# A change to a kernel

A Trainium2 kernel in raw Bass. Each change is traced through the code before it is run; then its result is given, and at the end why.

## The inputs

From the reference program:

~~~python
D_MODEL = 1024
BATCH = 1
SEQ = 1024
DEPTH = 1
DEC_BATCH = 8
DEC_SEQ = 1
PAST_LEN = 1024
PAGE_SIZE = 128
HEAD_DIM = 64
A_HEADS = 8
A_KV_HEADS = 4
A_GROUP = A_HEADS // A_KV_HEADS
D_ATTN = A_HEADS * HEAD_DIM
IDX_HEADS = 8
IDX_DIM = 64
TOPK_MAX = 256
Q_BLOCK = 128
N_BUCKETS = 32
MAX_DISTANCE = 128
H_HEADS = 8
H_KEY = 64
H_VAL = 64
D_HKEY = H_HEADS * H_KEY
D_HGRN = H_HEADS * H_VAL
HG_CHUNK = 64
D_MIX = D_ATTN + D_HGRN
EPS = 1e-6
SPLIT_WIDTHS = (D_ATTN, A_KV_HEADS * HEAD_DIM, A_KV_HEADS * HEAD_DIM, D_ATTN,
                IDX_HEADS * IDX_DIM, IDX_HEADS, IDX_DIM,
                D_HKEY, D_HKEY, D_HGRN, D_HGRN)
D_IN = sum(SPLIT_WIDTHS)
kernel_name = 'hymba_dsa_hgrn2_step'
F32 = jnp.float32
_drawn_inputs = setup_inputs
def setup_inputs(seed: int = 0) -> dict:
    key = jax.random.key(seed)
    ks = jax.random.split(key, 16)
    n_pages = PAST_LEN // PAGE_SIZE
    n_pool = (DEC_BATCH * n_pages * 5) // 4
    nrm = jax.random.normal
    page_table = jax.random.permutation(ks[0], n_pool)[:DEC_BATCH * n_pages]
    page_table = page_table.reshape(DEC_BATCH, n_pages).astype(jnp.int32)
    return {
        'x_prompt': nrm(ks[1], (BATCH, SEQ, D_MODEL), F32),
        'x_sample': nrm(ks[2], (DEC_BATCH, DEC_SEQ, D_MODEL), F32),
        'cache_k': nrm(ks[3], (DEPTH, n_pool, PAGE_SIZE, A_KV_HEADS, HEAD_DIM), F32),
        'cache_v': nrm(ks[4], (DEPTH, n_pool, PAGE_SIZE, A_KV_HEADS, HEAD_DIM), F32),
        'cache_ik': nrm(ks[5], (DEPTH, n_pool, PAGE_SIZE, IDX_DIM), F32),
        'state_hgrn': 0.5 * nrm(ks[6], (DEPTH, DEC_BATCH, H_HEADS, H_KEY, H_VAL), F32),
        'page_table': page_table,
        'rel_bias': 0.5 * nrm(ks[7], (N_BUCKETS, A_HEADS), F32),
        'ln_g': 1.0 + 0.1 * nrm(ks[8], (DEPTH, D_MODEL), F32),
        'w_in': nrm(ks[9], (DEPTH, D_MODEL, D_IN), F32) * D_MODEL ** -0.5,
        'q_norm_g': 1.0 + 0.1 * nrm(ks[10], (DEPTH, HEAD_DIM), F32),
        'k_norm_g': 1.0 + 0.1 * nrm(ks[11], (DEPTH, HEAD_DIM), F32),
        'hgrn_lb': nrm(ks[12], (DEPTH + 1, D_HKEY), F32),
        'hgrn_norm_g': 1.0 + 0.1 * nrm(ks[13], (DEPTH, H_VAL), F32),
        'w_out': nrm(ks[14], (DEPTH, D_MIX, D_MODEL), F32) * D_MIX ** -0.5,
    }
def setup_inputs(seed=0):
    import zlib
    import numpy as np
    out = dict(_drawn_inputs(seed))
    spreads = {}
    factors = {'rel_bias': 3.125, 'q_norm_g': 8.0}
    for name, (base, spread) in spreads.items():
        noise = np.random.default_rng([zlib.crc32(name.encode()), seed]).standard_normal(out[name].shape)
        drawn = base * np.exp(spread * noise) if base else spread * noise
        out[name] = __import__('jax').numpy.asarray(drawn.astype(out[name].dtype))
    for name, factor in factors.items():
        out[name] = (out[name] * factor).astype(out[name].dtype)
    return out
~~~

## The kernel

This version passes the check below. Parts that the changes do not touch are left out, as marked.

~~~python
import numpy as np
import concourse.bass as bass
from concourse import mybir
from contextlib import ExitStack
F32 = mybir.dt.float32
F32R = mybir.dt.float32r
BF16 = mybir.dt.bfloat16
F16 = mybir.dt.float16
I32 = mybir.dt.int32
ACT = mybir.ActivationFunctionType
ALU = mybir.AluOpType
AX = mybir.AxisListType
P = 128
D = 1024
KC = D // P
T = 1024
NT = T // P
SB = 8
TT = T + SB
# ... lines 20 to 25 left out
SUB = 32
# ... lines 27 to 31 left out
UW = 256
# ... lines 33 to 41 left out
def rows(i):
    return P if i < NT else SB
CHUNKS = [(0, 384), (384, 384), (768, 264)]
UNITS = [("ix", 0), ("iq", 0), ("iq", 1), ("gh", 0), ("hg", 0), ("hv", 0), ("hv", 1),
# ... lines 46 to 49 left out
NUO = D // UW
UIX = UNITS.index(("ix", 0))
XW = IH + HD
# ... lines 53 to 59 left out
MIX_AT = [35, 37, 39, 42, 45, 48, 53, 59]
MIX_ROWS_AT = [33, 33, 38, 41, 44, 47, 52, 57]
OUT_AT = [41, 43, 45, 47, 49, 51, 52, 54, 55, 58, 62]
# ... lines 63 to 70 stand in the diff
        return [(x, "T", b, c) for x, b, c in FRONT]
    if u == 1 or u == NU - 1:
        return []
# ... lines 74 to 82 left out
    return [(u, "N", i, 0) for i in range(NT + 1)]
JOB0 = [0]
for _u in range(NU + NUO):
# ... lines 86 to 97 stand in the diff
QUERIES_AT = JOB0[LAST] + 15
ROWS_AT = JOB0[LAST - 2]
BUILD_AT = {JOB0[LAST] + q: i for q, i in ((4, 0), (6, 1), (8, 2), (10, 3), (12, 4), (14, 5), (16, 6), (17, 7))}
BANK = [n % 4 if n < JOB0[LAST] else (n - JOB0[LAST]) % 2 for n in range(JOB0[NU])]
PREV = [max([m for m in range(n) if BANK[m] == BANK[n]], default=-1) for n in range(JOB0[NU])]
# ... lines 103 to 112 left out
CHUNK0 = [JOB0[u + 2] + 4 for u in HGU]
# ... lines 114 to 122 left out
def hymba_step(nc, x_prompt, x_sample, w_main, w_ix, cache_kt, cache_v, cache_ikt, state, pages,
# ... lines 124 to 126 left out
    with ExitStack() as ctx:
        cur = [16512]
# ... lines 129 to 132 left out
        def sb(name, shape, dt=F32):
            off = cur[0]
            cur[0] += (size(shape, dt) + 31) // 32 * 32
            assert cur[0] <= 229344, (name, cur[0])
            return at(name, shape, dt, off)
        def over(start, *parts):
            out = []
            for name, shape, dt in parts:
                out.append(at(name, shape, dt, start))
                start += (size(shape, dt) + 31) // 32 * 32
            out.append(start)
            return out
        def sem(name):
            return ctx.enter_context(nc.semaphore(name))
        def ge(eng, s, v):
            if v > 0:
                eng.wait_ge(s, v)
        IDN = sb("ident", [P])
# ... lines 151 to 155 left out
        STAT = sb("x_stats", [4, NT + 1])
        LG = sb("ln_gain", [KC])
# ... lines 158 to 174 left out
        SQK = sb("qk_square_sums", [3, NT + 1, 12])
        SHO = sb("ho_square_sums", [3, NT, 8])
        DE = sb("chunk_decay", [2, NT])
# ... lines 178 to 198 left out
        XR0 = cur[0]
        XH = sb("xT_high", [KC, TT], F32R)
        XL = sb("xT_low", [KC, TT], F32R)
        QS, KA, KB, _ = over(XR0, ("qT_stack", [AH, TT], F32R), ("kT_high", [KVH, TT], F32R),
                             ("kT_low", [KVH, TT], F32R))
        WR = sb("w_raw", [2, 4, UW])
        W0 = cur[0]
        VP = [over(W0 + o, (f"page_values_{x}", [NPG, UW], F32))[0]
              for x, o in enumerate((-8192, 0, 16384, 8192, 24576))]
        WH = sb("w_high", [2, KC, UW], F32R)
        WL = sb("w_low", [2, KC, UW], F32R)
        S0T, VBT, QHP, _e = over(W0 + 8192, ("state_in", [SB, NG, HD], F32), ("v_spread", [SB, NG, HD], F32),
                                 ("hq_padded", [SB * NG, BR], F32))
        assert _e <= cur[0]
        S0 = cur[0]
        SC = sb("scores", [SCW])
        SCS = sb("scores_sample", [PAST + 32])
        R0_ = cur[0]
        RB = sb("relu", [2, T])
        XB, _e = over(S0, ("x_rows", [6, D], F32))
        assert _e <= cur[0]
        MSK, = over(S0, ("mask", [SCW], BF16))[:1]
        HOR, HGR, HOSM, _e = over(S0 + SCW * 2, ("ho_in", [2, 512], F32), ("hgate_in", [2, 512], F32),
                                  ("ho_sample", [HD], F32))
        assert _e <= S0 + SCW * 4
        QR, KR, _ = over(S0 + SCW * 2, ("q_rows", [2, 512], F32), ("k_rows", [2, KVH, 2, HD], F32))
        SQ, _ = over(S0 + SCW * 2, ("square", [512], F32))
        XRS, YST, _ = over(S0 + SCW * 4, ("x_res", [2, UW], F32), ("y_rows", [2, UW], F32))
        MSKS, _e = over(S0 + SCW * 4, ("mask_sample", [PAST + 16], BF16))
        assert _e <= R0_, (_e, R0_)
        PTP, _e = over(S0 + SCW * 4, ("prob_T", [NPG, BR], F32))
        assert _e <= R0_, (_e, R0_)
        FB, QB, _ = over(R0_, ("decay_log", [T], F32), ("hq", [T], F32))
        PSM, _ = over(cur[0], ("prob_sample", [PAST + 4], F32))
        JK0 = cur[0]
        JK = sb("flag", [PAST + 8], F16)
        CU = sb("flag_count", [PAST + 8], F16)
        QRS, KRS, _e = over(JK0, ("q_rows_sample", [512], F32), ("k_rows_sample", [KVH, 2, HD], F32))
        assert _e <= cur[0]
        IKT2, _ = over(S0 + SCW * 4, ("index_keys_T2", [PAST], F32))
        JA, _ = over(JK0, ("square_junk", [D], BF16))
        AGR, _ = over(JK0, ("agate_in", [2, 512], F32))
        I0 = cur[0]
# ... lines 242 to 247 stand in the diff
        HV, HK, QI, ATB, HO, _e = over(I0, ("hv", [NT + 1, 512], F32), ("hk", [T], F32), ("q_decayed", [T], F32),
                               ("intra", [2, 2, P], F32), ("ho_rows", [NT, P], F32))
        QD, _ = over(_e - NT * P * 4, ("q_decayed_ref", [T], F32))
        assert _e <= cur[0], (_e, cur[0])
        OSM, _ = over(I0, ("out_by_head", [SB, UW], F32))
        AO, PB, _e = over(I0, ("attn_out", [NT + 1, 512], F32), ("prob", [3, T], F32))
        KP = [over(o, (f"page_keys_{x}", [2, 512], F32))[0]
              for x, o in enumerate((W0 - 8192, W0 - 4096, W0, W0 + 4096, S0 + SCW * 2, S0 + SCW * 2 + 4096))]
        QPD, JKS, CUS, _ = over(I0, ("q_padded", [2, SB, 32], F32), ("flag_sample", [PAST + 8], F16),
                                ("flag_count_sample", [PAST + 8], F16))
        assert _e <= cur[0]
        TRF, ANT, _ = over(cur[0], ("causal_add_f", [P], F32), ("antidiagonal", [P], F32))
# ... lines 260 to 266 stand in the diff
        KT = sb("k_ref", [NT * SUB * 10])
        KTN = sb("k_rows_h", [2, P])
        INM = sb("intra_mask", [2, P])
        ST_OFF = cur[0]
# ... lines 271 to 273 left out
        IXT, IKN, _e = over(H0, ("ix_T", [TT], F32), ("ik_rows", [NT + 1, HD], F32))
        IKT, _e = over(_e, ("index_keys_T", [3, PAST], F32))
        assert _e <= H0 + 8192 + 10240 + 1024
        IQP, _ = over(ST_OFF + 2048, ("iq_padded", [4, BR], F32))
        RSM, _e = over(H0, ("relu_sample", [PAST + 1], F32))
        BRAW, = over(R0_, ("bias_raw", [AH, NEAR], F32))[:1]
        BL, = over(R0_, ("bias_low", [AH, NEAR], F32R))[:1]
        VT, BH, PT0, PT1, _e = over(H0, ("values_T", [NT, UW], F32), ("bias_high", [AH, NEAR], F32R),
                                    ("pT_0", [NT, P], F32), ("pT_1", [NT, P], F32))
        assert _e <= cur[0], (_e, cur[0])
        PTS = [PT0, PT1, PT2]
        PSA = ctx.enter_context(nc.psum_tensor("psum", [P, 8 * 512], F32))
        def ps(bank, n=512, r=P, r0=0, o=0):
            return PSA[r0:r, bank * 512 + o:bank * 512 + o + n]
        d_q = nc.dram_tensor("q_spill", [TT, 512], F32).ap()
        d_k = nc.dram_tensor("k_spill", [TT, UW], F32).ap()
# ... lines 290 to 309 left out
        OH, REL, _ = over(ST_OFF, ("bucket_of_distance", [UL], F32), ("rel_bias", [AH], F32))
        def row0(i):
            return min(i, NT) * P
# ... lines 313 to 347 left out
        def inverse_root(eng, link, out, x, tmp, done=None):
            link(eng.tensor_scalar(out.bitcast(I32), x.bitcast(I32), -0.5, 1597463007.0, ALU.mult, ALU.add))
            for n in range(3):
                link(eng.tensor_tensor(tmp, out, out, ALU.mult))
                link(eng.tensor_tensor(tmp, tmp, x, ALU.mult))
                link(eng.tensor_scalar(tmp, tmp, -0.5, 1.5, ALU.mult, ALU.add))
                last = eng.tensor_tensor(out, out, tmp, ALU.mult)
                if n < 2 or done is None:
# ... lines 356 to 368 stand in the diff
            ref = b4[:, :, SUB // 2 - 1]
            for x in range(4):
# ... lines 371 to 394 left out
            last.then_inc(s["k_decayed_ready"], 1)
        def split_half(gp, u, h):
# ... lines 397 to 403 stand in the diff
            for h in range(2):
                split_half(gp, u, h)
        def load_rows(sp, i):
# ... lines 407 to 415 left out
            sp.dma_start(KR[:, sl, :, 0, :], d_k[row0(i):row0(i) + P, :].rearrange("t (h d) -> t h d", d=HD))\
                .then_inc(s[f"qk_rows_in{sl}"], 16)
            sp.dma_start(QR[:, sl, :], d_q[row0(i):row0(i) + P, :]).then_inc(s[f"qk_rows_in{sl}"], 16)
# ... lines 419 to 428 left out
        def load_key_pages(eng, numbers, n):
            first, x = n // SB * 4, n % 6
            if n < 2:
                eng.wait_ge(s["weights_low_ready"], 2 * NU)
            elif n < 4:
                eng.wait_ge(s["job_done"], JOB0[NU])
# ... lines 435 to 571 left out
        def gp_tail(gp, link, numbers):
            def roots(t):
                x, out, tmp = (t[:, k, :, :].rearrange("p i h -> p (i h)") for k in (0, 1, 2))
# ... lines 575 to 654 left out
        def act_query_tile(act, i):
# ... lines 656 to 658 left out
            act.activation(QS[HD:P, 1:AH:2, c], hi, ACT.Copy).then_inc(s["q_high_ready"], 1)
        def act_sample_queries(act):
            act.wait_ge(s["sample_q_transposed"], 1)
            act.wait_ge(s["sample_q_cleared"], 1)
            for kv2 in range(2):
                for g in range(2):
                    dst = bass.AP(QPD, kv2 * HD * 512 + 2 * kv2 + g, [[512, HD], [256 + 4, 2], [4 * 32, 2], [32 + 8, 4]])
                    src = ps(6, 32, (g + 1) * HD, g * HD)\
# ... lines 667 to 669 left out
        def act_bias(act):
            act.wait_ge(s["bias_in"], 16)
            act.wait_ge(s["intra_products_ready"], NT * NG)
            act.activation(BH[:, :, :], BRAW[:, :, :], ACT.Copy).then_inc(s["bias_high_ready"], 1)
        def mix_high(act, x):
            i = ORDER[x]
            for h in (1, 0):
                if h == 0 and i < NT:
                    act.wait_ge(s["mix_gated"], x + 1 - (x > ORDER.index(NT)))
                    src = AO[:, i, :]
                else:
                    act.wait_ge(s["mix_transposed"], 2 * x + h + 1)
                    src = ps(5 + h)
                src = src.rearrange("p (k t) -> p k t", t=P)[:, :, 0:rows(i)]
                act.activation(XH[:, 4 * h:4 * h + 4, row0(i):row0(i) + rows(i)], src, ACT.Copy)\
                    .then_inc(s["mix_high_ready"], 1)
        def act_tail(act, link, high_w):
            def sample(kind, b):
                if kind == "hgrn":
                    act.wait_ge(s["sample_hgrn_ready"], 1)
                    act.activation(ps(6, HD, BR, o=320), ps(6, HD, BR, o=256), ACT.Square, accum_out=MN[0:BR, 0:1])
                    act.activation(HOSM[0:BR, :], ps(6, HD, BR, o=256), ACT.Copy).then_inc(s["sample_hgrn_copied"], 1)
# ... lines 692 to 789 left out
        def dve_rows(dve, link, chain):
            dve.wait_ge(s["job_copied"], JOB0[UNITS.index(("q", 1)) + 1])
            x, out, tmp = (SQK[:, k, :, :].rearrange("p i h -> p (i h)") for k in (0, 1, 2))
# ... lines 793 to 808 left out
        def dve_tail(dve, link):
# ... lines 810 to 822 left out
            def mix_low(x):
                i = ORDER[x]
                c = slice(row0(i), row0(i) + rows(i))
                for n, h in enumerate((1, 0)):
                    dve.wait_ge(s["mix_high_ready"], 2 * x + n + 1)
                    src = AO[:, i, :] if h == 0 and i < NT else ps(5 + h)
                    src = src.rearrange("p (k t) -> p k t", t=P)[:, :, 0:rows(i)]
# ... lines 830 to 945 left out
        def pe_build(pe, i):
            pe.wait_ge(s["qk_normed"], i + 1)
            if i == 0:
                pe.wait_ge(s["job_copied"], JOB0[LAST])
# ... lines 950 to 963 left out
        def pe_tail(pe):
            def scores(m):
                t, h = tile(m), m % AH
                w = P * (t + 1)
                if m == 0:
                    pe.wait_ge(s["job_copied"], JOB0[NU])
# ... lines 970 to 1013 left out
            def mix(x):
# ... lines 1015 to 1020 left out
                for h in range(2):
                    ge(pe, s["mix_low_ready"], 2 * x)
                    for k in range(4):
                        rows_ = HOR[0:r, x % 2, :] if h else AO[0:r, i, :] if i == NT else AGR[0:r, x % 2, :]
                        src = rows_[:, k * P:(k + 1) * P]
                        last = pe.transpose(ps(5 + h, r, o=k * P), src, IDN[0:r, 0:r])
                    last.then_inc(s["mix_transposed"], 1)
            def out(y):
                v, x = OUTS[y]
                sl, i = (NU + v) % 2, ORDER[x]
                if x == 0:
                    pe.wait_ge(s["weights_low_ready"], 2 * (NU + v) + 2)
# ... lines 1033 to 1042 left out
            def sample(kind, b):
# ... lines 1044 to 1097 left out
                elif kind == "values":
                    pair, half = b // 2, b % 2
                    if half == 0:
                        for x in (2 * pair, 2 * pair + 1):
                            pe.wait_ge(s[f"pages_in{x % 6}"], KEY_PAGES[x % 6] + 128 * (x // 6 + 1))
                        ge(pe, s["sample_out_copied"], pair)
# ... lines 1104 to 1106 left out
                    out_ = [ps(6, UW, 32 * x + AH, 32 * x, pair % 2 * UW) for x in range(2)]
# ... lines 1108 to 1141 left out
        def _(sp):
            def load_x(g):
                for i in range(3 * g, 3 * g + 3):
                    sp.dma_start(x_buf(i)[0:rows(i)], x_rows(i)).then_inc(s[f"x_in{i}"], 16)
            load_x(0)
# ... lines 1147 to 1155 stand in the diff
            for dst, src in ((PT_[0:1, :], pages), (LBR[:, :, :], lbs), (BITF[:, :], c_bits),
                             (QG[:, :], q_g), (KG[:, :], k_g), (HNG[:, :], hn_g),
                             (E8[0:8, :], c_e8[0]), (E8H[0:8, :], c_e8[1]), (OH[0:32, :], c_oh), (REL[0:32, :], rel),
                             (INM[:, :, :], c_masks[:, 0:256]),
                             (HM[0:BR, :], c_masks[0:BR, 656:674]), (TRF[:, :], c_masks[:, 400:528]), (ANT[:, :], c_masks[:, 528:656])):
                sp.dma_start(dst, src).then_inc(s["const_in"], 16)
            load_weights(sp, 2)
            load_weights(sp, 3)
# ... lines 1164 to 1169 left out
            load_weights(sp, 4)
            staged = 0
            for u in range(3, NU):
                kind, a = UNITS[u]
                late = LATE if (u == 3 or u - 2 in HGU) and u < LAST else -1
                if u + 2 < NU and late < 0:
                    load_weights(sp, u + 2)
# ... lines 1177 to 1179 left out
                for q, (v, form, i, c) in enumerate(jobs(u)):
                    n = JOB0[u] + q
                    kind, a = UNITS[v]
                    if q == late and u + 2 < NU:
                        load_weights(sp, u + 2)
# ... lines 1185 to 1189 left out
                    if kind in STAGED:
                        ge(sp, s["job_copied"], n + 1)
# ... lines 1192 to 1195 left out
                        else:
                            dst = dst[row0(i):row0(i) + rows(i), a * UW:(a + 1) * UW]
                        sp.dma_start(dst, STG[0:rows(i), staged % 4, :]).then_inc(s[f"rows_out{staged % 4}"], 16)
                        staged += 1
                if kind == "hv":
                    ge(sp, s["job_copied"], JOB0[u + 1])
                    for hh in range(2):
                        src = HV[0:SB, NT, a * UW:(a + 1) * UW].rearrange("b (j h v) -> b h j v", h=2, v=HD)
                        sp.dma_start(d_hv.ap()[hh, :, 2 * a:2 * a + 2, :], src[:, hh]).then_inc(s["hv_out"], 16)
                if u - 3 in HGU[:NG - 1]:
                    j = HGU.index(u - 3)
                    ge(sp, s["chunk_output_copied"], NT * (j + 1))
# ... lines 1208 to 1211 left out
        def _(gp):
            chain = [0]
            def link(ins):
                chain[0] += 1
                ins.then_inc(s["gp_chain"], 1)
                gp.wait_ge(s["gp_chain"], chain[0])
# ... lines 1218 to 1221 left out
            def prep(j):
                if j < NG - 1:
                    gp.wait_ge(s["decay_sums_ready"], j + 1)
                    ge(gp, s["chunk_output_ready"], NT * j)
                    ge(gp, s["state_updated"], NT * j)
                    ge(gp, s["ho_out"], 16 * j)
# ... lines 1228 to 1244 left out
            def chunk(kind, j, c):
# ... lines 1246 to 1254 left out
            def load_index_keys(bp):
                if bp == 3:
                    gp.wait_ge(s["x_transposed"], 2 * KC)
                for g in range(NPG):
                    ge(gp, s[f"index_pages_in{bp}"], 16 * g)
# ... lines 1260 to 1263 left out
                        .then_inc(s[f"index_pages_in{bp}"], 16)
            gp.wait_ge(s["init_gp"], 3)
# ... lines 1266 to 1272 stand in the diff
            link(gp.tensor_scalar(PGX[:, :], PGX[:, :], float(HD), 0.0, ALU.mult, ALU.add))
            link(gp.tensor_tensor(PGX[:, :], PGX[:, :], ROWN[:, :], ALU.add))
# ... lines 1275 to 1284 left out
            for u in range(2, NU):
# ... lines 1286 to 1307 left out
                for n in range(JOB0[u], JOB0[u + 1]):
                    for event in EVENTS.get(n, ()):
                        chunk(*event)
                    if n == JOB0[LAST] + 8:
                        load_key_pages(gp, numbers, 1)
                    if u in HGU[1:] and n - JOB0[u] in (1, 3):
                        split_half(gp, u + 1, (n - JOB0[u]) // 2)
            gp_tail(gp, link, numbers)
        @block.scalar
        def _(act):
            chain = [0]
            def link(ins):
                chain[0] += 1
                ins.then_inc(s["act_chain"], 1)
                act.wait_ge(s["act_chain"], chain[0])
            def squares(i):
                r = rows(i)
                act.wait_ge(s[f"x_in{i}"], 16)
# ... lines 1326 to 1336 stand in the diff
                if u == 2:
                    act.wait_ge(s["job_done"], IX_JOBS)
                elif NU > u > 2:
                    act.wait_ge(s["job_done"], JOB0[u - 1])
                elif u == NU:
                    act.wait_ge(s["sample_values_done"], SB)
                elif u == NU + 1:
                    act.wait_ge(s["sample_values_done"], SB)
                    act.wait_ge(s["sample_attn_out"], 16 * KVH)
                elif u > NU + 1:
# ... lines 1347 to 1353 stand in the diff
                c = slice(j, j + 1)
                act.activation(KSS[:, j, :], FS[:, j, :], ACT.Identity, scale=NOML[:, c], bias=OML[:, c])
                act.activation(FS[:, j, :], FS[:, j, :], ACT.Identity, scale=OML[:, c], bias=LB[:, c])
                act.activation(HK[:, :], FB[:, :], ACT.Identity, scale=NOML[:, c], bias=OML[:, c])
                act.activation(FB[:, :], FB[:, :], ACT.Ln, scale=OML[:, c], bias=LB[:, c]).then_inc(s["decay_logs_ready"], 1)
# ... lines 1359 to 1368 left out
            def prep_heads(j):
                act.wait_ge(s["q_decayed_ready"], j + 1)
                for hh in range(2):
                    r = slice(hh * HD, hh * HD + HD)
                    last = act.activation(QT[r, hh, :], QD[r, :], ACT.Copy)
                last.then_inc(s["q_by_head_ready"], 1)
            def chunk(kind, j, c):
                n = NT * j + c
                if kind == "intra":
                    act.wait_ge(s["intra_products_ready"], n + 1)
                    ge(act, s["chunk_output_ready"], n - 1)
                    src = ps(6 + n % 2, 256).rearrange("p (i h t) -> p i h t", h=2, t=SUB)
                    for i in range(NSUB):
                        w = SUB * (i + 1)
                        act.activation(ATB[0:w, n % 2, :, i * SUB:(i + 1) * SUB], src[0:w, i], ACT.Copy)
                    act.activation(KTN[:, n % 2, :], ps(6 + n % 2, P, o=256), ACT.Copy).then_inc(s["intra_copied"], 1)
                elif kind == "keys":
                    act.wait_ge(s["state_part_ready"], n + 1)
                    ge(act, s["state_updated"], n - 1)
                    for hh in range(2):
                        r, o = slice(hh * HD, (hh + 1) * HD), hh * HD
                        last = act.activation(TMP[r, n % 2, o:o + HD], ps(5, HD, o + HD, o, o), ACT.Copy,
                                              scale=DE[r, 1, c:c + 1])
                    last.then_inc(s["state_part_decayed"], 1)
                else:
                    act.wait_ge(s["chunk_output_ready"], n + 1)
                    if c == 0:
                        ge(act, s["ho_out"], 16 * j)
                    if c == 0:
                        act.wait_ge(s["q_by_head_ready"], j + 1)
                    for hh in range(2):
                        act.activation(ps(4, HD, o=P + hh * HD), ps(4, HD, o=hh * HD), ACT.Square, scale=HD ** -0.5,
                                       accum_out=SHO[:, 0, c, 2 * j + hh:2 * j + hh + 1])
                    act.activation(HO[:, c, :], ps(4, P), ACT.Copy, scale=HD ** -0.5).then_inc(s["chunk_output_copied"], 1)
            staged = [0]
            def evac(unit, q):
# ... lines 1405 to 1410 left out
                if kind == "iq":
                    t0, cw = CHUNKS[c]
# ... lines 1413 to 1425 left out
                elif kind == "ix":
                    t0, cw = CHUNKS[c]
# ... lines 1428 to 1431 left out
                elif kind == "hg":
                    t0, cw = CHUNKS[c]
                    hi = min(T - t0, cw)
# ... lines 1435 to 1439 left out
                    last = act.activation(dst[:, t0:t0 + hi], ps(bank, hi), fn)
                    if c == 2:
                        last = act.activation(samp[:, a, :], ps(bank, SB, o=hi), fn)
                elif kind == "hv":
                    last = act.activation(HV[0:r, i, a * UW:(a + 1) * UW], ps(bank, UW, r), ACT.Copy)
                elif kind in STAGED:
                    g = staged[0]
                    ge(act, s[f"rows_out{g % 4}"], 16 * (g // 4))
                    last = act.activation(STG[0:r, g % 4, :], ps(bank, UW, r),
                                          ACT.Silu if kind in ("gh", "ga") else ACT.Copy)
                    if kind in ("q", "k"):
                        h0 = AH if kind == "k" else a * 4
                        for h in range(4):
                            last = act.activation(ps(bank, HD, r, o=UW + h * HD), ps(bank, HD, r, o=h * HD), ACT.Square,
# ... lines 1454 to 1456 left out
            def index_rows():
                act.wait_ge(s["job_copied"], IX_JOBS)
                act.activation(IKNEW[0:HD, :], IXT[0:HD, T:TT:2], ACT.Copy)
                act.activation(IKNEW[HD:P, :], IXT[0:HD, T + 1:TT:2], ACT.Copy).then_inc(s["new_index_keys_ready"], 1)
                for g, (lo, hi) in enumerate(((0, 5), (5, NT), (NT, NT + 1))):
                    act.wait_ge(s["index_rows_transposed"], min(g, 1) + 1)
                    r = rows(lo)
                    src = ps(6 + min(g, 1), 512, r)[:, (lo - 5 * min(g, 1)) * XW:(hi - 5 * min(g, 1)) * XW]\
                        .rearrange("p (i n) -> p i n", n=XW)
                    act.activation(IW[0:r, lo:hi, :], src[:, :, HD:XW], ACT.Copy, scale=float(IH ** -0.5 * HD ** -0.5))
                    act.activation(IKN[0:r, lo:hi, :], src[:, :, 0:HD], ACT.Copy).then_inc(s["index_rows_copied"], 1)
                act.wait_ge(s["bias_table_ready"], 1)
                act.activation(UT[0:AH, :], ps(4, UL, AH), ACT.Copy, scale=8.0).then_inc(s["bias_table_copied"], 1)
            def index_relu(m):
# ... lines 1471 to 1473 left out
                ge(act, s["index_scores_added"], m - 1)
                act.activation(RB[:, m % 2, 0:w], ps(4 + 2 * (m % 2), w), ACT.Relu).then_inc(s["index_relu_ready"], 1)
            def lower_bounds():
                act.wait_ge(s["init_dve"], 2)
                link(act.activation(LB[:, :], OML[:, :], ACT.Sigmoid))
                link(act.activation(OML[:, :], OML[:, :], ACT.Sigmoid, scale=-1.0))
                link(act.activation(NOML[:, :], OML[:, :], ACT.Copy, scale=-1.0))
            act.wait_ge(s["init_dve"], 1)
            act.activation(RI[:, 0, 0:1], CNT[:, 0:1], ACT.Square)
# ... lines 1483 to 1494 stand in the diff
                    high_w(u + 1)
                if u == HGU[0]:
# ... lines 1497 to 1508 stand in the diff
                    for m in ITEMS_AT.get(n, ()):
                        index_relu(m)
                    if n == SAMPLE_AT:
# ... lines 1512 to 1526 left out
                    for event in EVENTS.get(n, ()):
                        chunk(*event)
                    if n == BIAS_AT:
                        act_bias(act)
                    if n in BUILD_AT:
                        act_query_tile(act, BUILD_AT[n])
                        if n == JOB0[NU] - 1:
                            act.activation(RI[:, 0, 0:1], IDN[:, 0:1], ACT.Exp)
                    if n == QUERIES_AT:
                        act_sample_queries(act)
            act_tail(act, link, high_w)
        @block.vector
        def _(dve):
            chain = [0]
            def link(ins):
                chain[0] += 1
                ins.then_inc(s["dve_chain"], 1)
                dve.wait_ge(s["dve_chain"], chain[0])
            dve.memset(STAT[:, 0, :], 1.0)
# ... lines 1546 to 1550 left out
            def x_roots(g):
                c = slice(3 * g, 3 * g + 3)
                dve.wait_ge(s["x_squares_ready"], 3 * g + 3)
                x, y, tmp = STAT[:, 1, c], STAT[:, 3, c], STAT[:, 2, c]
                link(dve.tensor_scalar(x, STAT[:, 0, c], 1.0 / D, EPS, ALU.mult, ALU.add))
                link(dve.tensor_scalar(y.bitcast(I32), x.bitcast(I32), -0.5, 1597463007.0, ALU.mult, ALU.add))
# ... lines 1557 to 1575 stand in the diff
                dve.tensor_copy(BITI[:, :], BITF[:, :])
                dve.wait_ge(s["init_gp"], 4)
                number = CBI[:, SROUNDS:SROUNDS + 1]
# ... lines 1579 to 1584 left out
            def low_index(n, u, i, c):
                t0, cw = CHUNKS[c]
                dve.wait_ge(s["job_copied"], n + 1)
                if u == UIX:
                    hi = min(T - t0, cw)
                    for stack in (IB[0:HD, t0:t0 + hi], IA[HD:P, t0:t0 + hi]):
                        last = dve.tensor_tensor(stack, ps(BANK[n], hi, HD), f(IA[0:HD, t0:t0 + hi]), ALU.subtract)
                else:
                    lo, hi = max(2 * P - t0, 0), min(T - t0, cw)
                    j = 2 * UNITS[u][1] + i
                    dst = slice(t0 + lo - 2 * P, t0 + hi - 2 * P)
# ... lines 1596 to 1654 left out
            def masks():
                link(dve.tensor_tensor(CAND[:, 0:6], U[:, 0:6], XM[:, 0:6], ALU.bitwise_xor))
                count(lambda k: CAND[:, k:k + 1].bitcast(F32), ALU.is_gt, chain[0])
                chain[0] += 6
                link(dve.tensor_scalar(NEED[:, 0:6], CNT[:, 0:6], -1.0, float(TOPK), ALU.mult, ALU.add))
# ... lines 1660 to 1681 stand in the diff
                        if m == 0:
                            index_weights()
                        add_scores(m)
# ... lines 1685 to 1708 left out
            dve_tail(dve, link)
        @block.tensor
# ... lines 1711 to 1723 stand in the diff
                bank = 6 + n % 2
                v = HV[:, c, j * P:(j + 1) * P]
                if kind == "intra":
# ... lines 1727 to 1729 left out
                    ge(pe, s["intra_copied"], n - 1)
# ... lines 1731 to 1737 left out
                    pe.transpose(ps(bank, P, o=256), KT[:, o + c * P:o + (c + 1) * P], IDN[:, :]).then_inc(s["intra_products_ready"], 1)
                elif kind == "keys":
                    pe.wait_ge(s["intra_copied"], n + 1)
                    ge(pe, s["state_part_decayed"], n)
                    pe.matmul(ps(5, P), KTN[:, n % 2, :], v, start=True, stop=True).then_inc(s["state_part_ready"], 1)
                else:
                    ge(pe, s["state_updated"], n)
                    ge(pe, s["chunk_output_copied"], n)
# ... lines 1746 to 1755 left out
            def index_item(m):
# ... lines 1757 to 1764 left out
                ge(pe, s["index_relu_ready"], m - 1)
# ... lines 1766 to 1771 left out
            def index_rows():
                pe.wait_ge(s["job_copied"], IX_JOBS)
                pe.wait_ge(s["x_low_ready"], KC * 3)
                for g, (lo, hi) in enumerate(((0, 5), (5, NT + 1))):
                    for i in range(lo, hi):
                        last = pe.transpose(ps(6 + g, XW, rows(i), o=(i - lo) * XW), IXT[0:XW, row0(i):row0(i) + rows(i)],
                                            IDN[0:XW, 0:XW])
# ... lines 1779 to 1799 left out
            def unit(group):
                begun = set()
                for q, (u, form, i, c) in enumerate(jobs(group)):
                    w, sl = width(u), u % 2
                    n = JOB0[group] + q
                    m = PREV[n]
                    if u not in begun:
                        begun.add(u)
                        pe.wait_ge(s["weights_low_ready"], 2 * u + 2)
                    if m >= 0:
# ... lines 1810 to 1821 stand in the diff
                        for x, ww in ((XH, WH), (XL, WH), (XH, WL)):
                            first, final = k == 0 and x is XH and ww is WH, k == KC - 1 and ww is WL
                            if form == "T":
                                t0, cw = CHUNKS[c]
                                m_ = XW if u == UIX else P
                                last = pe.matmul(ps(BANK[n], cw, m_), ww[:, sl, k, i * P:i * P + m_], x[:, k, t0:t0 + cw],
                                                 start=first, stop=final)
# ... lines 1829 to 1837 stand in the diff
                        sample_index()
                    if n == SAMPLE_SUM_AT:
                        sample_index_sum()
                    for event in EVENTS.get(n, ()):
                        chunk(*event)
# ... lines 1843 to 1846 left out
            transpose_x(0, range(KC))
# ... lines 1848 to 1852 left out
def _columns():
# ... lines 1854 to 1856 left out
    for kind, a in UNITS:
# ... lines 1858 to 1861 left out
        else:
            out.append([(part[kind] + a * UW, UW)])
# ... lines 1864 to 1930 left out
~~~

## The check

Each version is built for the chip and then run in the instruction-level simulator with its race detector on. The run must end, and the outputs must be finite and agree with the reference within bounds. A version can fail by a data race, a semaphore race, a deadlock, NaN or inf, wrong values, a read of memory that it has not written, or a refusal by the build. The simulator fills memory that was never written with NaN and refuses most reads of bytes that still belong to an earlier tile.

## Change 1, to the kernel above

~~~diff
--- before.py
+++ after.py
@@ -63,8 +63,11 @@
 HIGH_AT = {37: 0, 45: 1}
 def width(u):
     return XW if u == UIX else UW
-FRONT = [(0, 0, 0), (1, 0, 0), (1, 1, 0), (0, 0, 1), (0, 0, 2), (1, 0, 1), (1, 1, 1), (1, 0, 2), (1, 1, 2)]
-IX_JOBS = 5
+FRONT = [(x, b, c) for c in range(3) for x, b in ((0, 0), (1, 0), (1, 1))]
+IX_JOBS = 7
+X_AT = {(2, 3): (1, range(4)), (2, 7): (1, range(4, 8)), (4, 7): (2, range(4)), (5, 3): (2, range(4, 8))}
+def x_bank(c, k):
+    return (4, 5, 6, 7, 1, 2, 3, 4)[k] if c == 0 else 4 + k % 4
 def jobs(u):
     kind = UNITS[u][0] if u < NU else "out"
     if u == 0:
@@ -86,12 +89,12 @@
     JOB0.append(JOB0[-1] + len(jobs(_u)))
 LOWS = JOB0[3]
 ITEMS = [(t, 4 * half + h) for half in range(2) for t in range(2, NT) for h in range(4)]
-GROUPS = {6: [0], 7: [1], 8: [2], 9: [3], 10: [4], 11: [5], 12: [6], 13: [7, 8], 14: [9], 15: [10], 16: [11]}
+GROUPS = {8: [0], 9: [1], 10: [2], 11: [3], 12: [4], 13: [5, 6], 14: [7], 15: [8], 16: [9], 17: [10], 18: [11]}
 ITEMS_AT = {n: [4 * g + x for g in gs for x in range(4)] for n, gs in GROUPS.items()}
-KEYS_ROWS_AT, SAMPLE_AT, SAMPLE_SUM_AT = 5, 22, 23
+KEYS_ROWS_AT, SAMPLE_AT, SAMPLE_SUM_AT = 7, 22, 23
 def lows_for(t, h):
     chunk = t // 3
-    return max(IX_JOBS, (3, 7, 9)[chunk] if h < 4 else JOB0[2] + 2 * chunk + 2)
+    return max(IX_JOBS, (3, 6, 9)[chunk] if h < 4 else JOB0[2] + 2 * chunk + 2)
 LAST = NU - 2
 NUMBERS_AT = UNITS.index(("hg", 1))
 BIAS_AT = JOB0[LAST] + 12
@@ -242,6 +245,7 @@
         IQS = sb("iqT_stack", [IH, T - 2 * P], F32R)
         IA = sb("ikT_high_low", [T], F32R)
         IB = sb("ikT_low_high", [T], F32R)
+        WR1, = over(I0, ("w_raw_1", [2, 4, UW], F32))[:1]
         XB2, _ = over(I0 + IH // 2 * (T - 2 * P) * 4, ("x_rows_2", [3, D], F32))
         def x_buf(i):
             return XB[:, i, :] if i < 6 else XB2[:, i - 6, :]
@@ -260,7 +264,6 @@
         VN, PN, DG, _e = over(cur[0] - 2048, ("v_new", [UW], F32), ("prob_new", [BR], F32), ("diag", [BR], F32))
         assert _e <= cur[0]
         PT2, = over(cur[0], ("pT_2", [NT, P], F32))[:1]
-        XD, = over(cur[0] + 1024, ("x_scale_diag", [2, 3, P], F32))[:1]
         STG = sb("stage", [4, UW])
         H0 = cur[0]
         QT = sb("q_ref", [2, T])
@@ -356,13 +359,16 @@
                     link(last)
                 else:
                     last.then_inc(done, 1)
+        def raw(u):
+            return WR1 if u == 1 else WR
         def load_weights(sp, u):
             w = width(u)
             for h in range(2):
                 n = 2 * u + h
-                ge(sp, s["weights_low_ready"], n - 1)
+                if u > 1:
+                    sp.wait_ge(s["weights_low_ready"], n - 1)
                 src = w_ix[h] if u == UIX else w_main[u if u < UIX else u - 1, h]
-                sp.dma_start(WR[:, h, :, 0:w], src).then_inc(s[f"weights_in{h}"], 16)
+                sp.dma_start(raw(u)[:, h, :, 0:w], src).then_inc(s[f"weights_in{h}"], 16)
         def exponents(eng):
             b4 = FB[:, :].rearrange("p (n t) -> p n t", t=SUB)
             b8 = FB[:, :].rearrange("p (c t) -> p c t", t=P)
@@ -397,7 +403,7 @@
             w = width(u)
             gp.wait_ge(s["weights_high_ready"], 2 * u + h + 1)
             for k in range(4):
-                last = gp.tensor_tensor(WL[:, u % 2, 4 * h + k, 0:w], WR[:, h, k, 0:w],
+                last = gp.tensor_tensor(WL[:, u % 2, 4 * h + k, 0:w], raw(u)[:, h, k, 0:w],
                                         f(WH[:, u % 2, 4 * h + k, 0:w]), ALU.subtract)
             last.then_inc(s["weights_low_ready"], 1)
         def split_w(gp, u):
@@ -1147,9 +1153,9 @@
             sp.dma_start(IDN[:, :], c_ident).then_inc(s["ident_in"], 16)
             load_weights(sp, 0)
             sp.dma_start(LG[:, :], bass.AP(ln_g.tensor, 0, [[1, P], [P, KC]]), allow_slow_non_contiguous=True).then_inc(s["gain_in"], 16)
+            load_weights(sp, 1)
             load_x(1)
             load_x(2)
-            load_weights(sp, 1)
             for hh in range(2):
                 sp.dma_start(PGX[hh * HD:(hh + 1) * HD, :].rearrange("p (a g) -> p a g", g=NPG),
                              bass.AP(pages.tensor, hh * NPG, [[0, HD], [2 * NPG, SB // 2], [1, NPG]])).then_inc(s["page_rows_in"], 16)
@@ -1266,7 +1272,7 @@
             gp.iota(CBI[:, SROUNDS:SROUNDS + 1], [[0, 1]], base=0, channel_multiplier=1).then_inc(s["init_gp"], 1)
             for hh in range(2):
                 link(gp.iota(ROWN[hh * HD:(hh + 1) * HD, :], [[0, SB // 2 * NPG]], base=0, channel_multiplier=1))
-            gp.wait_ge(s["x_scale_ready"], 3)
+            gp.wait_ge(s["x_rows_scaled"], 2)
             split_w(gp, 0)
             split_w(gp, 1)
             gp.wait_ge(s["page_rows_in"], 32)
@@ -1326,11 +1332,14 @@
                 ge(act, s["x_squares_ready"], i)
                 act.activation(JA[0:r, :], x_buf(i)[0:r], ACT.Square,
                                accum_out=STAT[0:r, 0, i:i + 1]).then_inc(s["x_squares_ready"], 1)
+            def scale_rows(i):
+                act.wait_ge(s["x_roots_ready"], i // 3 + 1)
+                act.activation(x_buf(i), x_buf(i), ACT.Copy, scale=STAT[:, 3, i:i + 1]).then_inc(s["x_rows_scaled_act"], 1)
             def high_x(c, ks):
                 t0, cw = CHUNKS[c]
                 for k in ks:
                     act.wait_ge(s["x_transposed"], KC * c + k + 1)
-                    act.activation(XH[:, k, t0:t0 + cw], ps(4 + k % 4, cw), ACT.Copy, scale=LG[:, k:k + 1])\
+                    act.activation(XH[:, k, t0:t0 + cw], ps(x_bank(c, k), cw), ACT.Copy, scale=LG[:, k:k + 1])\
                         .then_inc(s["x_high_ready"], 1)
             def high_w(u):
                 w = width(u)
@@ -1347,7 +1356,7 @@
                     act.wait_ge(s["out_done"], OEND[u - NU - 2])
                 for h in range(2):
                     act.wait_ge(s[f"weights_in{h}"], 16 * (u + 1))
-                    act.activation(WH[:, u % 2, 4 * h:4 * h + 4, 0:w], WR[:, h, :, 0:w], ACT.Copy)\
+                    act.activation(WH[:, u % 2, 4 * h:4 * h + 4, 0:w], raw(u)[:, h, :, 0:w], ACT.Copy)\
                         .then_inc(s["weights_high_ready"], 1)
             def prep_log(j):
                 act.wait_ge(s["job_copied"], JOB0[HGU[j] + 1])
@@ -1483,12 +1492,12 @@
             for i in range(3):
                 squares(i)
             high_w(0)
+            scale_rows(2)
+            act.wait_ge(s["gain_in"], 16)
+            high_x(0, range(4))
+            high_w(1)
+            high_x(0, range(4, KC))
             for i in range(3, 6):
-                squares(i)
-            act.wait_ge(s["gain_in"], 16)
-            high_x(0, range(KC))
-            high_w(1)
-            for i in range(6, NT + 1):
                 squares(i)
             for u in (0, *range(2, NU)):
                 if 1 < u < NU - 1 and u - 2 not in HGU[:NG - 1]:
@@ -1497,12 +1506,22 @@
                     lower_bounds()
                 for q in range(len(jobs(u))):
                     n = JOB0[u] + q
+                    if n == 1:
+                        for i in (6, 7):
+                            squares(i)
+                        scale_rows(5)
+                    if n == 2:
+                        squares(NT)
+                    if (n, 3) in X_AT:
+                        high_x(*X_AT[n, 3])
                     evac(u, q)
+                    if n == 3:
+                        scale_rows(7)
+                    if (n, 7) in X_AT:
+                        high_x(*X_AT[n, 7])
                     if u - 2 in HGU[:NG - 1] and q == HIGH_BEHIND:
                         high_w(u + 1)
-                    if n < 4:
-                        high_x(1 + n // 2, range(4 * (n % 2), 4 * (n % 2) + 4))
-                    if n == 4:
+                    if n == IX_JOBS - 1:
                         high_w(2)
                     if n == KEYS_ROWS_AT:
                         index_rows()
@@ -1557,19 +1576,20 @@
                 for n in range(3):
                     link(dve.tensor_tensor(tmp, y, y, ALU.mult))
                     link(dve.scalar_tensor_tensor(tmp, tmp, -0.5, x, ALU.mult, ALU.mult))
-                    link(dve.scalar_tensor_tensor(y, tmp, 1.5, y, ALU.add, ALU.mult))
-            def x_scale(g):
-                if g == 2:
-                    dve.wait_ge(s["x_transposed"], KC)
-                for i in range(3 * g, 3 * g + 3):
-                    r = rows(i)
-                    dve.tensor_scalar(XD[0:r, g % 2, i % 3, 0:r], IDN[0:r, 0:r], STAT[0:r, 3, i:i + 1], None, ALU.mult)\
-                        .then_inc(s["x_scale_ready"], 1)
+                    last = dve.scalar_tensor_tensor(y, tmp, 1.5, y, ALU.add, ALU.mult)
+                    if n < 2:
+                        link(last)
+                last.then_inc(s["x_roots_ready"], 1)
+                dve.wait_ge(s["x_roots_ready"], g + 1)
+            def scale_rows(i):
+                r = rows(i)
+                dve.tensor_scalar(x_buf(i)[0:r], x_buf(i)[0:r], STAT[0:r, 3, i:i + 1], None, ALU.mult)\
+                    .then_inc(s["x_rows_scaled"], 1)
             def low_x(c, ks):
                 t0, cw = CHUNKS[c]
                 for k in ks:
                     dve.wait_ge(s["x_high_ready"], KC * c + k + 1)
-                    dve.scalar_tensor_tensor(XL[:, k, t0:t0 + cw], ps(4 + k % 4, cw), LG[:, k:k + 1],
+                    dve.scalar_tensor_tensor(XL[:, k, t0:t0 + cw], ps(x_bank(c, k), cw), LG[:, k:k + 1],
                                              f(XH[:, k, t0:t0 + cw]), ALU.mult, ALU.subtract).then_inc(s["x_low_ready"], 1)
             def constants():
                 dve.wait_ge(s["const_in"], CONSTS_IN)
@@ -1660,22 +1680,27 @@
                 for k, sc, w in tiles:
                     dve_mask(dve, link, k, P, sc, w, JK, CU, MSK[:, SC0[k + 2]:SC0[k + 2] + w])
                     dve.wait_ge(s["masks_ready"], k + 1)
-            dve.wait_ge(s["ident_in"], 16)
             x_roots(0)
-            x_scale(0)
-            x_roots(1)
-            x_scale(1)
+            for i in (0, 1):
+                scale_rows(i)
             dve.wait_ge(s["gain_in"], 16)
             low_x(0, range(KC))
-            x_roots(2)
-            x_scale(2)
+            x_roots(1)
+            for i in (3, 4):
+                scale_rows(i)
             for u in (0, 2, 3):
                 for q, (v, form, i, c) in enumerate(jobs(u)):
                     n = JOB0[u] + q
+                    if (n, 3) in X_AT:
+                        low_x(*X_AT[n, 3])
                     if n < LOWS:
                         low_index(n, v, i, c)
-                    if n < 4:
-                        low_x(1 + n // 2, range(4 * (n % 2), 4 * (n % 2) + 4))
+                    if (n, 7) in X_AT:
+                        low_x(*X_AT[n, 7])
+                    if n == 2:
+                        x_roots(2)
+                        for x in (6, NT):
+                            scale_rows(x)
                     if n == 4:
                         constants()
                     for m in ITEMS_AT.get(n, ()):
@@ -1711,13 +1736,16 @@
         def _(pe):
             def transpose_x(c, ks):
                 t0, cw = CHUNKS[c]
-                pe.wait_ge(s["x_scale_ready"], 3 * c + 3)
+                if c == 0 and ks[0] == 0:
+                    pe.wait_ge(s["ident_in"], 16)
+                pe.wait_ge(s["x_rows_scaled"], 2 * c + 2)
+                pe.wait_ge(s["x_rows_scaled_act"], c + 1)
                 for k in ks:
-                    ge(pe, s["x_low_ready"], KC * c + k - 3)
+                    if c > 0 or k == 7:
+                        pe.wait_ge(s["x_low_ready"], KC * c + k - 3 if c > 0 else 1)
                     for i in range(3 * c, 3 * c + 3):
                         r = rows(i)
-                        last = pe.matmul(ps(4 + k % 4, r, o=row0(i) - t0), x_buf(i)[0:r, k * P:(k + 1) * P],
-                                         XD[0:r, c % 2, i % 3, 0:r], start=True, stop=True)
+                        last = pe.transpose(ps(x_bank(c, k), r, o=row0(i) - t0), x_buf(i)[0:r, k * P:(k + 1) * P], IDN[0:r, 0:r])
                     last.then_inc(s["x_transposed"], 1)
             def chunk(kind, j, c):
                 n = NT * j + c
@@ -1810,12 +1838,12 @@
                         pe.wait_ge(s["job_copied"], m + 1)
                         if m < LOWS:
                             pe.wait_ge(s["index_low_ready"], m + 1)
-                    if group == 0 and n > 0:
+                    if group == 0 and n > 0 and u > 0:
                         pe.wait_ge(s["x_low_ready"], KC * (c + 1))
                     items = ITEMS_AT.get(n - 1, ())
                     for k in range(KC):
-                        if n == 0:
-                            pe.wait_ge(s["x_low_ready"], k + 1)
+                        if group == 0 and u == UIX:
+                            pe.wait_ge(s["x_low_ready"], KC * c + k + 1)
                         if k % 2 == 1:
                             for item in items[(k - 1) * len(items) // KC:(k + 1) * len(items) // KC]:
                                 index_item(item)
@@ -1829,9 +1857,11 @@
                             else:
                                 last = pe.matmul(ps(BANK[n], w, rows(i)), x[:, k, row0(i):row0(i) + rows(i)],
                                                  ww[:, sl, k, 0:w], start=first, stop=final)
+                        if k < KC - 1 and (n, k) in X_AT:
+                            transpose_x(*X_AT[n, k])
                     last.then_inc(s["job_done"], 1)
-                    if n < 4:
-                        transpose_x(1 + n // 2, range(4 * (n % 2), 4 * (n % 2) + 4))
+                    if (n, KC - 1) in X_AT:
+                        transpose_x(*X_AT[n, KC - 1])
                     if n == KEYS_ROWS_AT:
                         index_rows()
                     if n == SAMPLE_AT:
~~~

### Trace

1. The hunks in order.
- `FRONT` now runs chunk by chunk, `IX_JOBS` is 7, and new `X_AT` and `x_bank` place the x transposes in banks 4-7, and in 1-3 for chunk 0.
- `GROUPS`, `KEYS_ROWS_AT` and `lows_for` move with it.
- `WR1` (8192 bytes) is laid over I0; `XD` goes.
- `raw(u)` picks WR1 for unit 1; `load_weights` waits only for `u > 1`; the low split reads `raw(u)`.
- SP issues `load_weights(sp, 1)` before x rows 3-8.
- GpSimd waits on `x_rows_scaled`.
- ScalarE gains `scale_rows`, `x_bank`, `raw(u)` and a new order.
- VectorE gains `x_roots_ready` and in-place `scale_rows`, and loses `x_scale`.
- TensorE uses `pe.transpose` on scaled rows, new waits, and transposes between the k steps of a job.

2. New job order. n=0 (0,0,0), 1 (1,0,0), 2 (1,1,0), 3 (0,0,1), 4 (1,0,1), 5 (1,1,1), 6 (0,0,2), 7 (1,0,2), 8 (1,1,2). Unit 0 ends at n=6, so `IX_JOBS = 7` agrees. `high_w(2)` at n=6 waits `job_done` 7, which covers every reader of weight slot 0. `lows_for` of 3, 6, 9 is the count after n=2, 5, 8. Second-half items of chunk 0 need 11; group 6 is at n=13, after it. Group 10 needs 15 and is at n=17. These close.

3. PSUM banks. Can chunk-0 transposes in banks 1-3 meet jobs 1-3 there? Job 1 has u=1 and waits `x_low_ready` KC*(0+1)=8, so all chunk-0 banks are read by then. Transpose k=7 reuses bank 4 and waits `x_low_ready` 1, which is k=0's last reader. Chunk 1, k=0 takes bank 4 with a wait of only 5, while bank 4 last held chunk-0 k=7 (needs 8). TensorE has already passed job 1's wait for 8, so this closes. Chunk 2 waits 13, 14, ... for the previous holders. Transposes inside jobs 2 and 5 go to banks 4-7, while those jobs use banks 2 and 1, so no open accumulation group is cleared. `index_rows` in banks 6 and 7 waits `x_low_ready` 24.

4. Deadlock over the front. ScalarE: squares 0-2, high_w(0), scale row 2 (roots 1), high_x(0, 0-3), high_w(1), high_x(0, 4-7), squares 3-5. VectorE: roots(0), rows 0 and 1, low_x(0), roots(1) (squares 6), rows 3 and 4. TensorE needs `x_rows_scaled` 2 and `x_rows_scaled_act` 1, both given.
At n=1 ScalarE does squares 6 and 7 and row 5, so job 2's k=3 transposes get counts 4 and 2. At n=2 it does square 8 and high_x(1, 0-3) before `evac`, matching TensorE's order. VectorE does low_x(1, 0-3), low index 2, low_x(1, 4-7), then roots(2), whose 9 squares exist. Row 7 is scaled after evac 3; rows 6 and 8 by VectorE. The counts 6 and 3 are there for the transposes after job 4. At job 5 both engines handle (2, 4-7) before its evacuation. No cycle is visible.

5. In-place scaling. Row 2 is read by squares(2), and `x_roots_ready` follows all three squares, so the write is ordered. VectorE passes `x_roots_ready` itself before using the roots, which the skill asks for on a same-engine read after write. STAT column 8 beyond its 8 rows holds the memset 1.0. Operands are legal: fp32 SBUF, and fp32 transpose into PSUM.

6. WR1 over I0. IQS holds 8*768*4 = 24576 bytes; XB2 takes the upper 12288 and WR1 the first 8192. Unit-1 evacuation into IQS follows jobs that wait `weights_low_ready` 4, so both splits have finished reading WR1. XB2's rows are read by transposes before unit 2's jobs. The overlap closes.

7. Loads of raw weights. Before, unit 1, h=0 (n=2) waited `weights_low_ready` 1, which implied that unit 0's half had landed and been consumed. Now `if u > 1` skips it. SP issues load 0 (h=0, h=1), the `LG` DMA, then load 1 with no wait between. Both loads carry `.then_inc(s[f"weights_in{h}"], 16)`. Different destinations, WR and WR1, remove the data overlap. Do they also separate the semaphore?

8. They do not. ScalarE's `high_w(0)` does `act.wait_ge(s[f"weights_in{h}"], 16 * (u + 1))`, that is 16, and `high_w(1)` waits 32 on the same semaphore. Up to 32 increments can be in flight from two DMAs when the wait for 16 is evaluated. Could the shared SP queue order them? The Trainium skill's DMA page says completion is not FIFO per issuing engine, that each engine posts its own +1, and that two DMAs in flight on one semaphore can pass a wait before the first has landed; it prescribes one semaphore per in-flight slot. Nothing on ScalarE before `high_w(0)` requires load 0: squares 0-2 wait only on `x_in0`..`x_in2`. The wait for 16 can therefore be met partly by load 1, and `WH[:, 0, ...]` may then be made from WR bytes that have not landed.

9. Is the same pattern harmless elsewhere? `x_in{i}` is one semaphore per row block. `rows_out{staged % 4}` has one per slot, and its wait precedes slot reuse. `index_pages_in` is waited to 16*g before each further gather. `const_in` and `page_rows_in` are waited to totals. Unit 2's load waits `weights_low_ready` 3 and 4, so it is ordered after earlier increments of each half were used. Units 0 and 1 alone share a count without an intervening wait.

10. Whether the new semaphore names `x_rows_scaled`, `x_rows_scaled_act` and `x_roots_ready` need a declaration depends on the lines that build `s`; they are left out, so that point is not decided here. Removing `XD` only frees space.

11. Ranking. Banks, aliasing, counts and engine order all close. The fault that stands is the removed wait: two unordered DMAs per half add to `weights_in0` and `weights_in1` while `high_w(0)` waits for 16. The conflict is present in the ordering itself, whichever load lands first. The forecast is a semaphore race on `weights_in0`, met at the first weight load. The main doubt is whether the detector treats DMAs from one issuing queue as ordered.

Verdict before the run: it fails with a semaphore race (chance of passing: 22 in 100).

### Result

The version failed with a semaphore race.

~~~text
SemaphoreRace: Activation (I-2642) waits for semaphore $104 weights_in0 >= 16, which can be met by SP (I-196) (incremented it to 16) and also by SP (I-199) (incremented it to 32): on hardware the wait may pass after either.
~~~

## Trying a fix

Steps 7, 8 and 11 found this. ScalarE's I-2642 waits for `weights_in0` >= 16; SP's I-196 (unit 0, to 16) and I-199 (unit 1, to 32) can both meet it. `weights_in1` has the same slip. Unit 1 needs its own semaphores; an SP wait would delay the early load and the rows behind it.

~~~diff
--- before.py
+++ after.py
@@ -360,6 +360,9 @@
                 else:
                     last.then_inc(done, 1)
+        W1_IN = [sem(f"weights_1_in{h}") for h in range(2)]
         def raw(u):
             return WR1 if u == 1 else WR
+        def landed(u, h):
+            return W1_IN[h] if u == 1 else s[f"weights_in{h}"]
         def load_weights(sp, u):
             w = width(u)
@@ -369,5 +372,5 @@
                     sp.wait_ge(s["weights_low_ready"], n - 1)
                 src = w_ix[h] if u == UIX else w_main[u if u < UIX else u - 1, h]
-                sp.dma_start(raw(u)[:, h, :, 0:w], src).then_inc(s[f"weights_in{h}"], 16)
+                sp.dma_start(raw(u)[:, h, :, 0:w], src).then_inc(landed(u, h), 16)
         def exponents(eng):
             b4 = FB[:, :].rearrange("p (n t) -> p n t", t=SUB)
@@ -1356,5 +1359,5 @@
                     act.wait_ge(s["out_done"], OEND[u - NU - 2])
                 for h in range(2):
-                    act.wait_ge(s[f"weights_in{h}"], 16 * (u + 1))
+                    act.wait_ge(landed(u, h), 16 * max(u, 1))
                     act.activation(WH[:, u % 2, 4 * h:4 * h + 4, 0:w], raw(u)[:, h, :, 0:w], ACT.Copy)\
                         .then_inc(s["weights_high_ready"], 1)
~~~

Unit 1 now counts to 16 on its own pair. On the shared pair unit 0 gives 16, unit 2 gives 32 and unit u gives 16 * u, and unit 2 is loaded only after `weights_low_ready` 3 or 4, hence after unit 0's wait. The risks are a left-out line that waits on `weights_in` with the old totals, the two extra semaphores, and a second fault hidden by the first. The printed orders close, so a pass is likely. Chance of passing: 80 in 100.

The patched version passed the check.

The run confirms that unit 1's own semaphores and the renumbered waits build and pass; the patched version was not run on a chip. The patch cures the fault for both halves: no load of unit 1 can now meet unit 0's wait for 16. It gives up no overlap and no part of the change, only two more semaphores. The forecast's risk in left-out lines did not show. No other printed place needs it.

## Why change 1 failed

The deciding rule is in the message, and the Trainium skill's page on DMA bandwidth and descriptors agrees: two DMAs in flight on one semaphore can pass a wait before the first has fully landed, giving stale reads on trn2. The kernel before the change was protected by `ge(sp, s["weights_low_ready"], n - 1)`, which for unit 1 waits for 1, then 2. A chip could build `WH` from unlanded bytes; not run.

The trace in hindsight. The trace's forecast was right, by the right cause. Steps 7 and 8 decided it. Step 8's "wait only on" is too narrow: `squares` also does `ge(act, s["x_squares_ready"], i)`, a count that ScalarE itself raises and that does not need load 0 either. The recount agrees on IX jobs at n = 0, 3, 6, on item needs 11 and 15, on bank waits 5 and 13, and on 8*768*4 = 24576 bytes. The result settles step 11's doubt: one issuing queue does not order the two increments for the detector. It also settles step 10's open point on the names, since the kernel was built and ran to the wait. Step 10's last sentence is wrong: `over` does not advance `cur[0]`, so `XD` reserved no space of its own. It lay on bytes of `STG` and `PT2`, and its removal only ends those overlaps. Step 6's start of IQS is printed: `I0 = cur[0]` stands directly before `IQS = sb("iqT_stack", [IH, T - 2 * P], F32R)`, and only the line that sets IH is left out; the patched version, which leaves that overlap alone and passes, supports it.

To carry over. When a load gets its own buffer and its wait for the old buffer's release is dropped, check whether that wait also ordered the second DMA's increment on a shared semaphore. The increment must still come after the consumer's wait for the first count, or after the increments that this wait counts.
